# A change to a kernel

A Trainium2 kernel in Tile for eight cores. Each change is traced through the code before it is run; then its result is given, and at the end why.

## The inputs

From the reference program:

~~~python
D_MODEL = 1024
BATCH = 1
SEQ = 1024
DEPTH = 1
CONV_WIDTH = D_MODEL // 2
CONV_KERNEL = 31
N_HEADS = 8
HEAD_DIM = 64
ATT_WIDTH = N_HEADS * HEAD_DIM
N_BRANCH = 2
D_FF = -(-8 * D_MODEL // (3 * 256)) * 256
IN_COLS = 2 * CONV_WIDTH + 3 * ATT_WIDTH + N_BRANCH * D_MODEL
Q_BLOCK = 128
EPS = 1e-6
kernel_name = "hybrid_conformer_stickbreaking_block"
_drawn_inputs = setup_float32
def setup_float32(seed: int = 0) -> dict:
    key = jax.random.key(0)
    ks = jax.random.split(key, 20)
    D = D_MODEL
    return {
        "x": _normal(ks[0], (BATCH, SEQ, D), 1.0),
        "c": _normal(ks[1], (BATCH, D), 1.0),
        "ada_w": _normal(ks[2], (DEPTH, D, 6 * D), D ** -0.5),
        "ada_b": _normal(ks[3], (DEPTH, 6 * D), 0.02),
        "pre_mix_g": 1.0 + _normal(ks[4], (DEPTH, D), 0.02),
        "post_mix_g": 1.0 + _normal(ks[5], (DEPTH, D), 0.02),
        "pre_ffn_g": 1.0 + _normal(ks[6], (DEPTH, D), 0.02),
        "post_ffn_g": 1.0 + _normal(ks[7], (DEPTH, D), 0.02),
        "w_in": _normal(ks[8], (DEPTH, D, IN_COLS), D ** -0.5),
        "conv_w": _normal(ks[9], (DEPTH, CONV_KERNEL, CONV_WIDTH), CONV_KERNEL ** -0.5),
        "conv_b": _normal(ks[10], (DEPTH, CONV_WIDTH), 0.02),
        "conv_ln_g": 1.0 + _normal(ks[11], (DEPTH, CONV_WIDTH), 0.02),
        "conv_ln_b": _normal(ks[12], (DEPTH, CONV_WIDTH), 0.02),
        "w_conv_out": _normal(ks[13], (DEPTH, CONV_WIDTH, D), CONV_WIDTH ** -0.5),
        "w_att_out": _normal(ks[14], (DEPTH, ATT_WIDTH, D), ATT_WIDTH ** -0.5),
        "w_o": _normal(ks[15], (DEPTH, D, D), D ** -0.5),
        "w_ffn_in": _normal(ks[16], (DEPTH, D, 2 * D_FF), D ** -0.5),
        "w_ffn_out": _normal(ks[17], (DEPTH, D_FF, D), D_FF ** -0.5),
    }
def setup_float32(seed=0):
    import zlib
    import numpy as np
    out = dict(_drawn_inputs(seed))
    spreads = {}
    factors = {'pre_mix_g': 4.644,
     'post_mix_g': 4.761,
     'pre_ffn_g': 4.712,
     'post_ffn_g': 23.298,
     'conv_b': 6.61,
     'conv_ln_g': 25.892,
     'conv_ln_b': 26.178}
    for name, (base, spread) in spreads.items():
        noise = np.random.default_rng([zlib.crc32(name.encode()), seed]).standard_normal(out[name].shape)
        drawn = base * np.exp(spread * noise) if base else spread * noise
        out[name] = __import__('jax').numpy.asarray(drawn.astype(out[name].dtype))
    for name, factor in factors.items():
        out[name] = (out[name] * factor).astype(out[name].dtype)
    return out
def setup_inputs():
    return {k: jnp.asarray(v).astype(jnp.bfloat16) for k, v in setup_float32(0).items()}
~~~

## The kernel

This version passes the check below. Lines that stand in the diff are not repeated here, as marked.

~~~python
from contextlib import ExitStack
from concourse import bass, mybir
from concourse.alu_op_type import AluOpType as ALU
from concourse.masks import make_identity
AF = mybir.ActivationFunctionType
BF = mybir.dt.bfloat16
F32 = mybir.dt.float32
I32 = mybir.dt.int32
# ... lines 9 to 16 stand in the diff
    pe, dve, act, pool_e, sp = nc.tensor, nc.vector, nc.scalar, nc.gpsimd, nc.sync
    SYNC = mybir.DependencyInfo(mybir.DependencyClass.Sync, mybir.DependencyReason.DATA)
    sb = es.enter_context(tc.sbuf_pool(name="sb", bufs=1))
    ps = es.enter_context(tc.psum_pool(name="ps", bufs=1))
    def T(name, shape, dt=BF, pool=None, **kw):
# ... lines 22 to 37 stand in the diff
    def bc(dst, src, **kw):
        i = nsem[0]
        nsem[0] += 1
        inc = cc.remote_dma_broadcast_einops(dst, src, remote_sem=cc.sems[i], **kw)
# ... lines 42 to 278 stand in the diff
        p = P([128, 512], tag="sm", bufs=1)
        for d in range(2):
# ... lines 281 to 350 stand in the diff
            a = T(f"aS{m}", [128, 512], pool=lp, tag=f"aS{m}", bufs=1)
# ... lines 352 to 378 stand in the diff
~~~

## The check

Each version is built for the chip and then run in the instruction-level simulator with its race detector on. The run must end, and the outputs must be finite and agree with the reference within bounds. A version can fail by a data race, a semaphore race, a deadlock, NaN or inf, wrong values, a read of memory that it has not written, or a refusal by the build. The simulator fills memory that was never written with NaN and refuses most reads of bytes that still belong to an earlier tile. Tile gives a tile its slot at its first write; tiles of one tag take their slots in the order in which the code first writes them, while other ready work may be reordered; a deadlock over slots is found when the kernel is built.

## Change 1, to the kernel above

~~~diff
--- before.py
+++ after.py
@@ -9,8 +9,9 @@
 GR = [list(range(8))]
 EPS = 1e-6
 NEG = -239616.0
+ALLC = ("core_a", "core_b", "hbm")
 def input_shard_spec():
-    return {}
+    return {"ada_w": (None, ALLC, None), "c": (None, ALLC)}
 def kernel(tc, ins, outs):
     nc = tc.nc
     es = ExitStack()
@@ -22,16 +23,15 @@
         return (pool or sb).tile(shape, dt, name=name, **kw)
     def P(shape, dt=F32, tag="mm", bufs=4, name=None):
         return ps.tile(shape, dt, name=name or tag, tag=tag, bufs=bufs)
-    mod1 = T("mod1", [128, 8, 2], F32)
-    mod2 = T("mod2", [128, 8, 4], F32)
+    mod1 = T("mod1", [128, 8, 16], F32)
+    mod2 = T("mod2", [128, 8, 32], F32)
     hA = [T(f"hA{h}", [128, 8, 8, 64]) for h in range(2)]
     h2A = [T(f"h2A{h}", [128, 8, 8, 64]) for h in range(2)]
     gR = [[T(f"gR{h}{i}", [128, 8, 64]) for i in range(2)] for h in range(2)]
     cR = [T(f"cR{h}", [128, 4, 64]) for h in range(2)]
     oR = [T(f"oR{h}", [128, 4, 64]) for h in range(2)]
     aR = [T(f"aR{h}", [128, 22, 64]) for h in range(2)]
-    FD = [nc.dram_tensor(f"FD{h}", [8, 128, 512], BF) for h in range(2)]
-    dsts = [mod1[:], mod2[:]] + [t[:] for t in hA + h2A + cR + oR + aR] + [t[:] for g in gR for t in g] + [t[:, :, :] for t in FD]
+    dsts = [mod1[:], mod2[:]] + [t[:] for t in hA + h2A + cR + oR + aR] + [t[:] for g in gR for t in g]
     NS = 24
     cc = es.enter_context(tc.collective(replica_groups=GR, shared_outs=dsts, sems=NS))
     nsem = [0]
@@ -42,237 +42,366 @@
         cc.wait_inc(cc.sems[i], inc, acquire=[dst])
     early = tc.sbuf_pool(name="early", bufs=1)
     ep = early.__enter__()
+    es.enter_context(tc.manual_schedule())
+    warm = T("warm", [128, 512])
+    dve.memset(warm[:], 0.0)
+    act.activation(warm[:, 0:1], warm[:, 0:1], AF.Sigmoid)
+    c1 = T("c1", [1, 128])
+    sp.dma_start(out=c1[:], in_=ins["c"][:, :])
+    ada1 = T("ada1", [128, 2048], pool=ep)
+    sp.dma_start(out=ada1[:], in_=ins["ada_w"][0][:, 0:2048])
     pid = sp.partition_id()
-    c8 = T("c8", [8, 128])
-    sp.dma_start(out=c8[:], in_=ins["c"][0].rearrange("(k p) -> k p", p=128))
-    ada1 = T("ada1", [128, 8, 256], pool=ep)
-    sp.dma_start(out=ada1[:], in_=ins["ada_w"][0].rearrange("(k p) c -> p k c", p=128)[:, :, bass.ds(pid * 256, 256)])
-    xh = [T(f"xh{h}", [128, 512]) for h in range(2)]
-    for h in range(2):
-        for d in range(2):
-            sp.dma_start(out=xh[h][64 * d:64 * d + 64, :], in_=ins["x"][0][bass.ds(pid * 64 + h * 512, 64), d * 512:(d + 1) * 512])
+    xh = T("xh", [128, 2, 512])
+    for d in range(2):
+        sp.dma_start(out=xh[64 * d:64 * d + 64], in_=ins["x"][0].rearrange("(h t) c -> t h c", h=2)[bass.ds(pid * 64, 64), :, d * 512:(d + 1) * 512])
     prm = T("prm", [128, 128])
     dve.memset(prm[:], 0.0)
-    sp.dma_start(out=prm[0:48, :], in_=ins["ada_b"][0].rearrange("(k p) -> k p", p=128))
+    act.dma_start(out=prm[0:48, :], in_=ins["ada_b"][0].rearrange("(k p) -> k p", p=128))
     for i, n in enumerate(["pre_mix_g", "post_mix_g", "pre_ffn_g", "post_ffn_g"]):
-        sp.dma_start(out=prm[48 + 8 * i:56 + 8 * i, :], in_=ins[n][0].rearrange("(k p) -> k p", p=128))
+        act.dma_start(out=prm[48 + 8 * i:56 + 8 * i, :], in_=ins[n][0].rearrange("(k p) -> k p", p=128))
     W = ins["w_in"][0].rearrange("(k p) c -> p k c", p=128)
     wi = T("wi", [128, 8, 576], pool=ep)
-    for i, base in ((0, 1024), (1, 1536), (2, 2048), (3, 0), (4, 512)):
-        sp.dma_start(out=wi[:, :, 64 * i:64 * i + 64], in_=W[:, :, bass.ds(pid * 64 + base, 64)])
-    for i, base in enumerate((2560, 3584)):
-        sp.dma_start(out=wi[:, :, 320 + 128 * i:448 + 128 * i], in_=W[:, :, bass.ds(pid * 128 + base, 128)])
-    for i, n in enumerate(["conv_ln_g", "conv_ln_b"]):
-        for f in range(4):
-            sp.dma_start(out=prm[80 + 4 * i + f:81 + 4 * i + f, :].rearrange("o (r p) -> o r p", r=8),
-                         in_=ins[n].rearrange("o (r f p) -> o f r p", f=4, p=16)[:, f])
-    for i in range(2):
-        sp.dma_start(out=prm[88:89, 64 * i:64 * i + 64], in_=ins["conv_b"][0:1, bass.ds(pid * 64, 64)])
-    cw = T("cw", [16, 2, 64])
-    dve.memset(cw[:], 0.0)
-    sp.dma_start(out=cw[0:15], in_=ins["conv_w"][0].rearrange("t c -> t c")[0:30].rearrange("(i two) c -> i two c", two=2)[:, :, bass.ds(pid * 64, 64)])
-    sp.dma_start(out=cw[15:16, 0, :], in_=ins["conv_w"][0][30:31, bass.ds(pid * 64, 64)])
-    ada2 = T("ada2", [128, 8, 512], pool=ep)
+    WSEG = ((1024, 64, 0), (1536, 64, 64), (2048, 64, 128), (0, 64, 192), (512, 64, 256), (2560, 128, 320), (3584, 128, 448))
+    def load_w(i):
+        base, n, o = WSEG[i]
+        return sp.dma_start(out=wi[:, :, o:o + n], in_=W[:, :, bass.ds(pid * n + base, n)])
+    def gate(dma, key):
+        tc.add_manual_dep(dma.ins, marks[key].ins.name, SYNC, reason="pace")
+    marks = {}
     ident = T("ident", [128, 128])
     make_identity(nc, ident[:])
-    identf = T("identf", [64, 64], F32)
-    dve.tensor_copy(identf[:], ident[0:64, 0:64])
+    mask = T("mask", [128, 128])
+    pool_e.memset(mask[:], NEG)
+    pool_e.affine_select(out=mask[:], in_=mask[:], compare_op=ALU.is_ge, fill=0.0, base=0, pattern=[[1, 128]], channel_multiplier=-1)
     id2 = T("id2", [128, 64])
     dve.tensor_tensor(id2[:], ident[:, 0:64], ident[:, 64:128], ALU.add)
     pairM = T("pairM", [128, 2, 64], F32)
     dve.tensor_copy(pairM[:], id2[:].unsqueeze(1).to_broadcast([128, 2, 64]))
-    zer = T("zer", [128, 1024])
-    dve.memset(zer[:], 0.0)
-    mask = T("mask", [128, 128])
-    dve.memset(mask[:], NEG)
-    pool_e.affine_select(out=mask[:], in_=mask[:], compare_op=ALU.is_ge, fill=0.0, base=0, pattern=[[1, 128]], channel_multiplier=-1)
     ones = T("ones", [128, 128])
     dve.memset(ones[:], 1.0)
     onesd = T("onesd", [128, 128])
     dve.memset(onesd[:], 1.0 / 512)
-    def rsqrt_col(ss, p, n):
-        v = T("rv", [128, 1], F32, tag="rv", bufs=4)
-        w = T("rw", [128, 1], F32, tag="rw", bufs=4)
-        y = T("ry", [128, 1], F32, tag="ry", bufs=4)
-        t = T("rt", [128, 1], F32, tag="rt", bufs=4)
-        dve.tensor_scalar(v[:p], ss, 1.0 / n, EPS, ALU.mult, ALU.add)
-        dve.tensor_scalar(w[:p], v[:p], -0.5, 0.0, ALU.mult, ALU.add)
-        dve.tensor_scalar(y[:p].bitcast(I32), v[:p].bitcast(I32), -0.5, 1597463007.0, ALU.mult, ALU.add)
+    identf = T("identf", [64, 64], F32)
+    pool_e.tensor_copy(identf[:], ident[0:64, 0:64])
+    zer = T("zer", [128, 1024])
+    pool_e.memset(zer[:], 0.0)
+    U2 = T("U2", [128, 1056])
+    pool_e.memset(U2[:], 0.0)
+    Rb = [T(f"Rb{i}", [128, 1032]) for i in range(2)]
+    for r in Rb:
+        pool_e.memset(r[:], 1.0)
+    def rsqrt_cols(ss, p, n, m=1):
+        w = T("rw", [128, 2], F32, tag="rw", bufs=4)
+        y = T("ry", [128, 2], F32, tag="ry", bufs=4)
+        t = T("rt", [128, 2], F32, tag="rt", bufs=4)
+        w, y, t = w[:p, 0:m], y[:p, 0:m], t[:p, 0:m]
+        dve.tensor_scalar(w, ss, -0.5 / n, -0.5 * EPS, ALU.mult, ALU.add)
+        dve.tensor_scalar(y.bitcast(I32), w.bitcast(I32), -0.5, 519526879.0, ALU.mult, ALU.add)
         for _ in range(2):
-            dve.scalar_tensor_tensor(t[:p], y[:p], w[:p], y[:p], ALU.mult, ALU.mult)
-            dve.scalar_tensor_tensor(y[:p], t[:p], 1.5, y[:p], ALU.add, ALU.mult)
+            if m == 1:
+                dve.scalar_tensor_tensor(t, y, w, y, ALU.mult, ALU.mult)
+            else:
+                dve.tensor_tensor(t, y, y, ALU.mult)
+                dve.tensor_tensor(t, t, w, ALU.mult)
+            dve.scalar_tensor_tensor(y, t, 1.5, y, ALU.add, ALU.mult)
         return y
-    junk = [T(f"junk{i}", [128, 512]) for i in range(2)]
-    jn = [0]
-    def row_rstd(src, n=1024):
-        ss = T("ss", [128, 1], F32, tag="ss", bufs=4)
-        jn[0] ^= 1
-        act.activation(junk[jn[0]][:], src, AF.Square, accum_out=ss[:])
+    junk = T("junk", [128, 512])
+    def sq_sum(src, ss):
+        act.activation(junk[:], src, AF.Square, accum_out=ss)
+    def pair_rstd(ss, m=1):
         sm = P([128, 8], tag="sm", bufs=1)
-        pe.matmul(sm[:, 0:1], lhsT=pairM[:].rearrange("p a b -> p (a b)"), rhs=ss[:], start=True, stop=True)
-        return rsqrt_col(sm[:, 0:1], 128, n)
-    def to_T(xs, A, B, dst):
+        pe.matmul(sm[:, 0:m], lhsT=pairM[:].rearrange("p a b -> p (a b)"), rhs=ss, start=True, stop=True)
+        return rsqrt_cols(sm[:, 0:m], 128, 1024, m)
+    def to_T(xs):
         tr = P([128, 4, 2, 64], BF, tag="tr", bufs=1)
         for kk in range(4):
             pe.transpose(tr[:, kk].rearrange("p d t -> p (d t)"), xs[:, kk * 128:(kk + 1) * 128], ident[:])
-        tmp = T("tTmp", [128, 2, 4, 64], F32, tag="tTmp", bufs=1)
-        dve.tensor_tensor(tmp[:], tr[:].rearrange("p k d t -> p d k t"),
+        return tr
+    def affine_T(tr, A, B, dst):
+        tmp = T("tTmp", [128, 2, 4, 64], tag="tTmp", bufs=1)
+        dve.tensor_tensor(tmp[:], tr.rearrange("p k d t -> p d k t"),
                           A.rearrange("p (d k) -> p d k", d=2).unsqueeze(3).to_broadcast([128, 2, 4, 64]), ALU.mult)
-        dve.tensor_tensor(dst.rearrange("p (d k) t -> p d k t", d=2), tmp[:],
-                          B.rearrange("p (d k) -> p d k", d=2).unsqueeze(3).to_broadcast([128, 2, 4, 64]), ALU.add)
-    cps = P([128, 8], BF, tag="sm", bufs=1)
-    pe.transpose(cps[:], c8[:], ident[0:8, 0:8])
-    csg = T("csg", [128, 8], F32)
-    act.activation(csg[:], cps[:], AF.Sigmoid)
-    cT = T("cT", [128, 8])
-    dve.tensor_tensor(cT[:], cps[:], csg[:], ALU.mult)
+        return dve.tensor_tensor(dst.rearrange("p (d k) t -> p d k t", d=2), tmp[:],
+                                 B.rearrange("p (d k) -> p d k", d=2).unsqueeze(3).to_broadcast([128, 2, 4, 64]), ALU.add)
+    cps = P([128, 2], BF, tag="sm", bufs=1)
+    pe.transpose(cps[:, 0:1], c1[:], ident[0:1, 0:1])
+    csg = T("csg", [128, 1], F32)
+    act.activation(csg[:], cps[:, 0:1], AF.Sigmoid)
+    cT = T("cT", [128, 1])
+    dve.tensor_tensor(cT[:], cps[:, 0:1], csg[:], ALU.mult)
     def modvec(ada, nch, dst, nm):
-        mp = P([128, 8], tag="sm", bufs=1)
+        mp = P([128, 32], tag="sm", bufs=1)
         for j in range(nch):
-            for k in range(8):
-                pe.matmul(mp[:, j:j + 1], lhsT=ada[:, k, j * 128:(j + 1) * 128], rhs=cT[:, k:k + 1], start=k == 0, stop=k == 7)
+            pe.matmul(mp[:, j:j + 1], lhsT=ada[:, j * 128:(j + 1) * 128], rhs=cT[:], start=True, stop=True)
         m = T(nm, [128, nch], F32)
-        dve.tensor_copy(m[:], mp[:, 0:nch])
+        marks[nm] = dve.tensor_copy(m[:], mp[:, 0:nch])
         bc(dst[:], m[:], repeat="R p f -> S p R f")
-    modvec(ada1, 2, mod1, "mo1")
-    xs1 = []
+    def modsum(src, o, n):
+        dve.tensor_reduce(md[:, o:o + n], src[:].rearrange("p r m -> p m r"), mybir.AxisListType.X, ALU.add)
+        dve.tensor_tensor(md[:, o:o + n], md[:, o:o + n], pT[:, o:o + n], ALU.add)
+    modvec(ada1, 16, mod1, "mo1")
+    load_w(0)
+    load_w(1)
+    pps = P([128, 128], BF, tag="ys", bufs=1)
+    pe.transpose(pps[:], prm[:], ident[:])
+    pT = T("pT", [128, 96], F32)
+    dve.tensor_copy(pT[:], pps[:, 0:96])
+    ssx = T("ssx", [128, 2], F32)
     for h in range(2):
-        rs = row_rstd(xh[h][:])
+        sq_sum(xh[:, h, :], ssx[:, h:h + 1])
+    rs = pair_rstd(ssx[:], 2)
+    trx = []
+    for h in range(2):
         xs = T(f"xs1{h}", [128, 512], pool=ep)
-        dve.tensor_scalar(xs[:], xh[h][:], rs[:], 0.0, ALU.mult, ALU.add)
-        xs1.append(xs)
-    pps = P([128, 128], BF, tag="sm", bufs=1)
-    pe.transpose(pps[:], prm[:], ident[:])
-    pT = T("pT", [128, 128], F32)
-    dve.tensor_copy(pT[:], pps[:])
+        dve.tensor_scalar(xs[:], xh[:, h, :], rs[:, h:h + 1], 0.0, ALU.mult, ALU.add)
+        tr = to_T(xs)
+        t = T(f"xT{h}", [128, 4, 2, 64], pool=ep)
+        act.activation(t[:], tr[:], AF.Copy)
+        trx.append(t)
+    for i in (2, 3, 4):
+        gate(load_w(i), "mo1")
     md = T("md", [128, 48], F32)
-    dve.tensor_tensor(md[:, 0:16], mod1[:].rearrange("p r j -> p (r j)"), pT[:, 0:16], ALU.add)
+    modsum(mod1, 0, 16)
     A1 = T("A1", [128, 8], F32)
     dve.scalar_tensor_tensor(A1[:], md[:, 8:16], 1.0, pT[:, 48:56], ALU.add, ALU.mult)
     for h in range(2):
         ht = T(f"hT{h}", [128, 8, 64])
-        to_T(xs1[h][:], A1[:], md[:, 0:8], ht[:])
+        marks["hT", h] = affine_T(trx[h][:], A1[:], md[:, 0:8], ht[:])
         bc(hA[h][:], ht[:], repeat="R p k t -> S p R k t")
-    cwp = P([128, 16], BF, tag="sm", bufs=1)
-    pe.transpose(cwp[:], cw[:].rearrange("i a c -> i (a c)"), ident[0:16, 0:16])
-    cwT = T("cwT", [128, 16])
+    for i in (5, 6):
+        gate(load_w(i), ("hT", 1))
+    pr2 = T("pr2", [16, 128])
+    dve.memset(pr2[:], 0.0)
+    for i, n in enumerate(["conv_ln_g", "conv_ln_b"]):
+        for f in range(4):
+            act.dma_start(out=pr2[4 * i + f:4 * i + f + 1, :].rearrange("o (r p) -> o r p", r=8),
+                          in_=ins[n].rearrange("o (r f p) -> o f r p", f=4, p=16)[:, f])
+    for i in range(2):
+        sp.dma_start(out=pr2[8:9, 64 * i:64 * i + 64], in_=ins["conv_b"][0:1, bass.ds(pid * 64, 64)])
+    cw = T("cw", [16, 2, 64])
+    dve.memset(cw[:], 0.0)
+    sp.dma_start(out=cw[0:15], in_=ins["conv_w"][0][0:30].rearrange("(i two) c -> i two c", two=2)[:, :, bass.ds(pid * 64, 64)])
+    sp.dma_start(out=cw[15:16, 0, :], in_=ins["conv_w"][0][30:31, bass.ds(pid * 64, 64)])
+    wps = P([128, 512], bufs=2)
+    for i in range(9):
+        w_ = pe.matmul(wps[:], lhsT=warm[:, 0:128], rhs=warm[:], start=True, stop=True)
+        if i == 0:
+            gate(w_, ("hT", 0))
+    cwp = P([128, 32], BF, tag="sm", bufs=1)
+    pe.transpose(cwp[:, 0:16], cw[:].rearrange("i a c -> i (a c)"), ident[0:16, 0:16])
+    pe.transpose(cwp[:, 16:32], pr2[:], ident[0:16, 0:16])
+    cwT = T("cwT", [128, 32])
     dve.tensor_copy(cwT[:], cwp[:])
+    cpar = T("cpar", [128, 16], F32)
+    dve.tensor_copy(cpar[:], cwp[:, 16:32])
     Dg = T("Dg", [128, 16, 64])
-    dve.tensor_tensor(Dg[:], id2[:].unsqueeze(1).to_broadcast([128, 16, 64]), cwT[:].unsqueeze(2).to_broadcast([128, 16, 64]), ALU.mult)
+    dve.tensor_tensor(Dg[:], id2[:].unsqueeze(1).to_broadcast([128, 16, 64]), cwT[:, 0:16].unsqueeze(2).to_broadcast([128, 16, 64]), ALU.mult)
+    AD = ins["ada_w"][0]
+    ada2 = T("ada2", [128, 4096], pool=ep)
+    wco = T("wco", [128, 4, 1024])
+    wao = T("wao", [128, 4, 1024])
+    wo = T("wo", [128, 8, 1024])
+    wf = T("wf", [128, 8, 704])
+    wfoA = T("wfoA", [128, 9, 1024])
+    wfo = [wfoA[:, F, :] for F in range(9)]
+    FI = ins["w_ffn_in"][0].rearrange("(k p) c -> p k c", p=128)
+    FO = ins["w_ffn_out"][0].rearrange("(r f p) c -> f r p c", f=22, p=16)
+    WO = ins["w_o"][0].rearrange("(k p) c -> p k c", p=128)
+    loads = []
+    def ld(dst, src):
+        loads.append(lambda: sp.dma_start(out=dst, in_=src))
+    for i in range(4):
+        ld(ada2[:, 1024 * i:1024 * i + 1024], AD[:, 2048 + 1024 * i:3072 + 1024 * i])
+    for t, n in ((wco, "w_conv_out"), (wao, "w_att_out")):
+        src = ins[n][0].rearrange("(r f p) c -> f r p c", f=4, p=16)
+        for f in range(4):
+            ld(t[:, f, :], src[f])
+    for k in range(8):
+        ld(wo[:, k, :], WO[:, k, :])
+    for k in range(4):
+        for i in range(2):
+            ld(wf[:, 2 * k:2 * k + 2, 352 * i:352 * i + 352], FI[:, 2 * k:2 * k + 2, bass.ds(pid * 352 + 2816 * i, 352)])
+    for F in range(9):
+        ld(wfo[F], FO[F])
+    def pace(inst, n=1):
+        for _ in range(n):
+            if loads:
+                d = loads.pop(0)()
+                tc.add_manual_dep(d.ins, inst.ins.name, SYNC, reason="pace")
     qT = T("qT", [64, 1024])
     kT = T("kT", [64, 1024])
     vt = T("vt", [128, 8, 64])
-    U2 = T("U2", [128, 1056])
-    dve.memset(U2[:], 0.0)
-    marks = {}
-    def mmK(out, h, c0, c1):
+    def mm8(out, w, c0, c1, src, n=1):
         for k in range(8):
-            i = pe.matmul(out, lhsT=wi[:, k, c0:c1], rhs=hA[h][:, :, k, :], start=k == 0, stop=k == 7)
+            i = pe.matmul(out, lhsT=w[:, k, c0:c1], rhs=src[:, :, k, :], start=k == 0, stop=k == 7)
+            if k % 4 == 3:
+                pace(i, n)
+            if k == 3:
+                yield
         return i
-    def proj_qk(h):
-        p = P([128, 512])
-        marks["qk", h] = mmK(p[:], h, 0, 128)
+    def proj_qk(h, n=1):
+        p = P([128, 512], bufs=2)
+        yield from mm8(p[:], wi, 0, 128, hA[h], n)
         act.activation(qT[:, h * 512:(h + 1) * 512], p[0:64, :], AF.Copy)
-        dve.tensor_copy(kT[:, h * 512:(h + 1) * 512], p[64:128, :])
-    def proj_v(h):
-        p = P([128, 4, 64])
+        act.activation(kT[:, h * 512:(h + 1) * 512], p[64:128, :], AF.Copy)
+        yield
+    def proj_v(h, n=1):
+        p = P([128, 4, 64], bufs=2)
         for b in range(4):
             for k in range(8):
                 for g in range(2):
                     i = pe.matmul(p[64 * g:64 * g + 64, b, :], lhsT=hA[h][:, 2 * b + g, k, :], rhs=wi[:, k, 128:192], start=k == 0, stop=k == 7)
-        marks["v", h] = i
+        pace(i, n)
         dve.tensor_copy(vt[:, 4 * h:4 * h + 4, :], p[:])
-    def proj_u(h):
-        p = P([128, 512])
-        marks["u", h] = mmK(p[:], h, 192, 320)
+    def proj_u(h, n=1):
+        p = P([128, 512], bufs=2)
+        yield from mm8(p[:], wi, 192, 320, hA[h], n)
         sg = T("usg", [64, 512], tag="usg", bufs=1)
         act.activation(sg[:], p[64:128, :], AF.Sigmoid)
         o = 30 + h * 512
         dve.tensor_tensor(U2[0:64, o:o + 512], p[0:64, :], sg[:], ALU.mult)
         dve.tensor_copy(U2[64:128, o - 1:o + 511], U2[0:64, o:o + 512])
-    def proj_g(h, i):
-        p = P([128, 512])
-        marks["g%d" % i, h] = mmK(p[:], h, 320 + 128 * i, 448 + 128 * i)
+        yield
+    def proj_g(h, i, n=1):
+        p = P([128, 512], bufs=2)
+        yield from mm8(p[:], wi, 320 + 128 * i, 448 + 128 * i, hA[h], n)
         gs = T(f"gS{h}{i}", [128, 512], pool=ep)
         act.activation(gs[:], p[:], AF.Sigmoid)
         bc(gR[h][i][:], gs[:], rearrange="R p (S t) -> S p R t", sizes=dict(t=64))
+        yield
     def conv(h):
-        p = P([128, 256], tag="ys", bufs=1)
+        p = P([128, 256], bufs=2)
         for i in range(16):
             for g in range(2):
                 c0 = h * 512 + g * 256 + 2 * i
-                pe.matmul(p[64 * g:64 * g + 64, :], lhsT=Dg[:, i, :], rhs=U2[:, c0:c0 + 256], start=i == 0, stop=i == 15)
+                m = pe.matmul(p[64 * g:64 * g + 64, :], lhsT=Dg[:, i, :], rhs=U2[:, c0:c0 + 256], start=i == 0, stop=i == 15)
+        pace(m, 2)
         cs = T("cS", [64, 512], tag="cS", bufs=2)
         for g in range(2):
-            dve.tensor_scalar(cs[:, g * 256:(g + 1) * 256], p[64 * g:64 * g + 64, :], pT[64 * g:64 * g + 64, 88:89], 0.0, ALU.add, ALU.add)
+            act.activation(cs[:, g * 256:(g + 1) * 256], p[64 * g:64 * g + 64, :], AF.Identity, bias=cpar[64 * g:64 * g + 64, 8:9])
         bc(cR[h][:], cs[:], rearrange="R (f p) (S t) -> S (R p) f t", sizes=dict(p=16, t=64))
-    Rb = [T(f"Rb{i}", [128, 1032]) for i in range(2)]
-    for r in Rb:
-        dve.memset(r[:], 1.0)
-    def attention(h):
-        o = P([64, 512], tag="o2", bufs=1)
-        for b in range(4 * h, 4 * h + 4):
-            L = (b + 1) * 128
-            nb = T("nb", [128, 1024], F32, tag="nb", bufs=2)
-            be = T("be", [128, 1024], tag="be", bufs=2)
-            for s0 in range(0, L, 512):
-                w = min(512, L - s0)
-                z = P([128, 512])
-                last = s0 + w == L
-                pe.matmul(z[:, 0:w], lhsT=qT[:, b * 128:(b + 1) * 128], rhs=kT[:, s0:s0 + w], start=True, stop=not last)
-                if last:
-                    pe.matmul(z[:, w - 128:w], lhsT=ident[:], rhs=mask[:], start=False, stop=True)
-                act.activation(nb[:, s0:s0 + w], z[:, 0:w], AF.Sigmoid, scale=-0.125)
-                act.activation(be[:, s0:s0 + w], z[:, 0:w], AF.Sigmoid, scale=0.125)
-            r = Rb[b % 2]
-            dve.tensor_tensor_scan(r[:, 2:L + 1][:, ::-1], nb[:, 1:L][:, ::-1], zer[:, 1:L], 1.0, ALU.mult, ALU.add)
-            dve.tensor_tensor(be[:, 0:L], be[:, 0:L], r[:, 2:L + 2], ALU.mult)
-            tr = P([128, 1024], BF, tag="tr", bufs=1)
-            for j in range(b + 1):
-                pe.transpose(tr[:, j * 128:(j + 1) * 128], be[:, j * 128:(j + 1) * 128], ident[:])
-            aT = T("aT", [128, 1024], tag="aT", bufs=2)
-            act.activation(aT[:, 0:L], tr[:, 0:L], AF.Copy)
-            for j in range(b + 1):
-                pe.matmul(o[:, (b % 4) * 128:(b % 4 + 1) * 128], lhsT=vt[:, j, :], rhs=aT[:, j * 128:(j + 1) * 128], start=j == 0, stop=j == b)
-        os_ = T("oS", [64, 512], tag="oS", bufs=2)
-        dve.tensor_copy(os_[:], o[:])
-        bc(oR[h][:], os_[:], rearrange="R (f p) (S t) -> S (R p) f t", sizes=dict(p=16, t=64))
-    def gate(dma, key):
-        tc.add_manual_dep(dma.ins, marks[key].ins.name, SYNC, reason="pace")
-    proj_qk(0)
-    proj_v(0)
-    attention(0)
-    proj_u(0)
-    conv(0)
-    proj_g(0, 0)
-    proj_g(0, 1)
-    proj_qk(1)
-    proj_v(1)
-    proj_u(1)
-    conv(1)
-    proj_g(1, 0)
-    proj_g(1, 1)
-    AD = ins["ada_w"][0].rearrange("(k p) c -> p k c", p=128)
-    gate(sp.dma_start(out=ada2[:], in_=AD[:, :, bass.ds(pid * 512 + 2048, 512)]), ("qk", 0))
-    wco = T("wco", [128, 4, 1024])
-    wao = T("wao", [128, 4, 1024])
-    for t, n, key in ((wco, "w_conv_out", ("u", 0)), (wao, "w_att_out", ("g0", 0))):
-        src = ins[n][0].rearrange("(r f p) c -> f r p c", f=4, p=16)
+    nbt, bet, aTt, ot = {}, {}, {}, {}
+    def att_z(b):
+        L = (b + 1) * 128
+        nb = T("nb", [128, 1024], F32, tag="nb", bufs=2)
+        be = T("be", [128, 1024], tag="be", bufs=2)
+        for s0 in range(0, L, 512):
+            w = min(512, L - s0)
+            z = P([128, 512], tag="z", bufs=2)
+            last = s0 + w == L
+            pe.matmul(z[:, 0:w], lhsT=qT[:, b * 128:(b + 1) * 128], rhs=kT[:, s0:s0 + w], start=True, stop=not last)
+            if last:
+                pe.matmul(z[:, w - 128:w], lhsT=ident[:], rhs=mask[:], start=False, stop=True)
+            act.activation(nb[:, s0:s0 + w], z[:, 0:w], AF.Sigmoid, scale=-0.125)
+            act.activation(be[:, s0:s0 + w], z[:, 0:w], AF.Sigmoid, scale=0.125)
+        r = Rb[b % 2]
+        dve.tensor_tensor_scan(r[:, 2:L + 1][:, ::-1], nb[:, 1:L][:, ::-1], zer[:, 1:L], 1.0, ALU.mult, ALU.add)
+        dve.tensor_tensor(be[:, 0:L], be[:, 0:L], r[:, 2:L + 2], ALU.mult)
+        bet[b] = be
+    def att_tr(b):
+        L = (b + 1) * 128
+        tr = P([128, 1024], BF, tag="tr", bufs=1)
+        for j in range(b + 1):
+            pe.transpose(tr[:, j * 128:(j + 1) * 128], bet[b][:, j * 128:(j + 1) * 128], ident[:])
+        aTt[b] = T("aT", [128, 1024], tag="aT", bufs=2)
+        act.activation(aTt[b][:, 0:L], tr[:, 0:L], AF.Copy)
+    def att_av(b):
+        h = b // 4
+        if b % 4 == 0:
+            ot[h] = P([64, 512], tag="o", bufs=1)
+        for j in range(b + 1):
+            pe.matmul(ot[h][:, (b % 4) * 128:(b % 4 + 1) * 128], lhsT=vt[:, j, :], rhs=aTt[b][:, j * 128:(j + 1) * 128], start=j == 0, stop=j == b)
+        if b % 4 == 3:
+            os_ = T("oS", [64, 512], tag="oS", bufs=2)
+            act.activation(os_[:], ot[h][:], AF.Copy)
+            bc(oR[h][:], os_[:], rearrange="R (f p) (S t) -> S (R p) f t", sizes=dict(p=16, t=64))
+    x2 = [T(f"x2{h}", [128, 512], F32) for h in range(2)]
+    ggb = []
+    def ln(h, res):
+        u = cR[h]
+        sm = P([128, 64], tag="sm", bufs=1)
         for f in range(4):
-            gate(sp.dma_start(out=t[:, f, :], in_=src[f]), key)
-    wo = T("wo", [128, 8, 1024])
-    for k in range(4):
-        gate(sp.dma_start(out=wo[:, 2 * k:2 * k + 2, :], in_=ins["w_o"][0].rearrange("(k p) c -> p k c", p=128)[:, 2 * k:2 * k + 2]),
-             ("g1", 0) if k < 2 else ("qk", 1))
-    wf = T("wf", [128, 8, 704])
-    FI = ins["w_ffn_in"][0].rearrange("(k p) c -> p k c", p=128)
-    for i in range(2):
-        gate(sp.dma_start(out=wf[:, :, 352 * i:352 * i + 352], in_=FI[:, :, bass.ds(pid * 352 + 2816 * i, 352)]), ("u", 1))
-    modvec(ada2, 4, mod2, "mo2")
-    dve.tensor_tensor(md[:, 16:48], mod2[:].rearrange("p r j -> p (r j)"), pT[:, 16:48], ALU.add)
+            pe.matmul(sm[:], lhsT=onesd[:], rhs=u[:, f, :], start=f == 0, stop=f == 3)
+        xc = T("xc", [128, 4, 64], F32, tag="xc", bufs=2)
+        dve.tensor_tensor(xc[:], u[:], sm[:].unsqueeze(1).to_broadcast([128, 4, 64]), ALU.subtract)
+        sq = T("sq", [128, 4, 64], tag="sq", bufs=1)
+        act.activation(sq[:], xc[:], AF.Square)
+        yield
+        sm = P([64, 1], tag="sm", bufs=1)
+        for f in range(4):
+            pe.matmul(sm[:], lhsT=sq[:, f, :], rhs=ones[:, 0:1], start=f == 0, stop=f == 3)
+        rs = rsqrt_cols(sm[:], 64, 512)
+        yield
+        sm = P([128, 64], tag="sm", bufs=1)
+        pe.matmul(sm[:], lhsT=rs.to_broadcast([64, 128]), rhs=identf[:], start=True, stop=True)
+        dve.tensor_tensor(xc[:], xc[:], sm[:].unsqueeze(1).to_broadcast([128, 4, 64]), ALU.mult)
+        yl = T("yl", [128, 4, 64], tag="yl", bufs=1)
+        for f in range(4):
+            dve.tensor_scalar(yl[:, f, :], xc[:, f, :], cpar[:, f:f + 1], cpar[:, 4 + f:5 + f], ALU.mult, ALU.add)
+        sg = T("ysg", [128, 4, 64], tag="ysg", bufs=1)
+        act.activation(sg[:], yl[:], AF.Sigmoid)
+        uc = T("uc", [128, 4, 64], tag="uc", bufs=2)
+        dve.tensor_tensor(uc[:], yl[:], sg[:], ALU.mult)
+        res.append(uc)
+        yield
+    def branch(h, i, wt, r, res):
+        p = P([128, 8, 64], tag="ys", bufs=1)
+        for m in range(8):
+            for f in range(4):
+                j = pe.matmul(p[:, m, :], lhsT=wt[:, f, m * 128:(m + 1) * 128], rhs=r[:, f, :], start=f == 0, stop=f == 3)
+            if m == 3:
+                yield
+        pace(j)
+        m_ = T(f"mg{i}", [128, 8, 64], tag=f"mg{i}", bufs=2)
+        dve.tensor_tensor(m_[:], p[:], gR[h][i][:], ALU.mult)
+        res.append(m_)
+        yield
+    def ystage(h, mm):
+        mg = T("mg", [128, 8, 64], tag="mg", bufs=1)
+        dve.tensor_tensor(mg[:], mm[0][:], mm[1][:], ALU.add)
+        yo = P([128, 512], tag="ys", bufs=1)
+        for k in range(8):
+            for d in range(2):
+                j = pe.matmul(yo[64 * d:64 * d + 64, :], lhsT=mg[:, k, :], rhs=wo[:, k, d * 512:(d + 1) * 512], start=k == 0, stop=k == 7)
+        pace(j)
+        ss = T("ss", [128, 1], F32, tag="ss", bufs=4)
+        sq_sum(yo[:], ss[:])
+        yield
+        rs = pair_rstd(ss[:])
+        dve.scalar_tensor_tensor(x2[h][:], yo[:], rs, ggb[0][:], ALU.mult, ALU.mult)
+        dve.tensor_tensor(x2[h][:], x2[h][:], xh[:, h, :], ALU.add)
+        ss = T("ss", [128, 1], F32, tag="ss", bufs=4)
+        sq_sum(x2[h][:], ss[:])
+        yield
+        rs = pair_rstd(ss[:])
+        xs = T("xs2", [128, 512], tag="xs2", bufs=1)
+        dve.tensor_scalar(xs[:], x2[h][:], rs, 0.0, ALU.mult, ALU.add)
+        yield
+        tr = to_T(xs)
+        ht = T(f"h2T{h}", [128, 8, 64])
+        affine_T(tr[:], A2[:], md[:, 24:32], ht[:])
+        bc(h2A[h][:], ht[:], repeat="R p k t -> S p R k t")
+        yield
+    def go(*gs):
+        for g in gs:
+            if callable(g):
+                g()
+            elif isinstance(g, tuple):
+                g[0](*g[1:])
+            else:
+                next(g, None)
+    qk0, u0, ga0, gb0 = proj_qk(0, 1), proj_u(0, 2), proj_g(0, 0, 2), proj_g(0, 1, 2)
+    qk1, u1, ga1, gb1 = proj_qk(1, 1), proj_u(1), proj_g(1, 0), proj_g(1, 1)
+    ucs, mgs = [[], []], [[], []]
+    L0, L1 = ln(0, ucs[0]), ln(1, ucs[1])
+    go(qk0, qk0, (proj_v, 0), (att_z, 0), (att_z, 1), u0, u0, (att_z, 2), (att_tr, 0), (att_tr, 1))
+    go(ga0, (att_z, 3), ga0, (att_av, 0), (att_av, 1), (conv, 0), (att_tr, 2), gb0, (att_tr, 3), gb0, (att_av, 2))
+    modvec(ada2, 32, mod2, "mo2")
+    go((att_av, 3))
+    go(qk1, qk1, L0, (proj_v, 1), (att_z, 4), L0, u1, L0, u1)
+    modsum(mod2, 16, 32)
     A2 = T("A2", [128, 8], F32)
     dve.scalar_tensor_tensor(A2[:], md[:, 32:40], 1.0, pT[:, 64:72], ALU.add, ALU.mult)
-    ggb = []
     for i, (m0, g0) in enumerate(((16, 56), (40, 72))):
         g = T(f"gg{i}", [128, 8])
         dve.tensor_tensor(g[:], md[:, m0:m0 + 8], pT[:, g0:g0 + 8], ALU.mult)
@@ -281,70 +410,29 @@
             for kk in range(4):
                 pe.matmul(p[64 * d:64 * d + 64, kk * 128:(kk + 1) * 128], lhsT=g[:, 4 * d + kk:4 * d + kk + 1].to_broadcast([128, 64]), rhs=ident[:], start=True, stop=True)
         gb = T(f"ggb{i}", [128, 512])
-        dve.tensor_copy(gb[:], p[:])
+        act.activation(gb[:], p[:], AF.Copy)
         ggb.append(gb)
+    yc0 = branch(0, 0, wco, ucs[0][0], mgs[0])
+    ya0 = branch(0, 1, wao, oR[0], mgs[0])
+    go(yc0, (att_z, 5), yc0, (att_tr, 4), ya0, ya0, (att_av, 4))
+    Y0 = ystage(0, mgs[0])
+    go((conv, 1), (att_z, 6), Y0, (att_tr, 5), ga1, Y0, (att_av, 5), ga1, L1, Y0, (att_z, 7), (att_tr, 6), gb1, L1, Y0, (att_av, 6), gb1, L1)
+    yc1 = branch(1, 0, wco, ucs[1][0], mgs[1])
+    go(yc1, yc1, (att_tr, 7))
     early.__exit__(None, None, None)
     lp = es.enter_context(tc.sbuf_pool(name="late", bufs=1, reuse_waits="tile"))
-    wfoA = T("wfoA", [128, 11, 1024])
-    wfoB = T("wfoB", [128, 11, 1024], pool=lp)
-    wfo = [(wfoA if F < 11 else wfoB)[:, F if F < 11 else F - 11, :] for F in range(22)]
-    FO = ins["w_ffn_out"][0].rearrange("(r f p) c -> f r p c", f=22, p=16)
-    for F in range(11):
-        gate(sp.dma_start(out=wfo[F], in_=FO[F]), ("g1", 1))
-    x2 = [T(f"x2{h}", [128, 512], F32) for h in range(2)]
-    def ystage(h):
-        u = cR[h]
-        sm = P([128, 3, 64], tag="ys", bufs=1)
-        for f in range(4):
-            pe.matmul(sm[:, 0, :], lhsT=onesd[:], rhs=u[:, f, :], start=f == 0, stop=f == 3)
-        xc = T("xc", [128, 4, 64], F32, tag="xc", bufs=1)
-        dve.tensor_tensor(xc[:], u[:], sm[:, 0, :].unsqueeze(1).to_broadcast([128, 4, 64]), ALU.subtract)
-        sq = T("sq", [128, 4, 64], tag="sq", bufs=1)
-        act.activation(sq[:], xc[:], AF.Square)
-        for f in range(4):
-            pe.matmul(sm[0:64, 1, 0:1], lhsT=sq[:, f, :], rhs=ones[:, 0:1], start=f == 0, stop=f == 3)
-        rs = rsqrt_col(sm[0:64, 1, 0:1], 64, 512)
-        pe.matmul(sm[:, 2, :], lhsT=rs[0:64, :].to_broadcast([64, 128]), rhs=identf[:], start=True, stop=True)
-        dve.tensor_tensor(xc[:], xc[:], sm[:, 2, :].unsqueeze(1).to_broadcast([128, 4, 64]), ALU.mult)
-        yl = T("yl", [128, 4, 64], F32, tag="yl", bufs=1)
-        for f in range(4):
-            dve.tensor_scalar(yl[:, f, :], xc[:, f, :], pT[:, 80 + f:81 + f], pT[:, 84 + f:85 + f], ALU.mult, ALU.add)
-        sg = T("ysg", [128, 4, 64], F32, tag="ysg", bufs=1)
-        act.activation(sg[:], yl[:], AF.Sigmoid)
-        uc = T("uc", [128, 4, 64], tag="uc", bufs=1)
-        dve.tensor_tensor(uc[:], yl[:], sg[:], ALU.mult)
-        mm = []
-        for i, (wt, r) in enumerate(((wco, uc), (wao, oR[h]))):
-            p = P([128, 8, 64])
-            for m in range(8):
-                for f in range(4):
-                    pe.matmul(p[:, m, :], lhsT=wt[:, f, m * 128:(m + 1) * 128], rhs=r[:, f, :], start=f == 0, stop=f == 3)
-            m_ = T(f"mg{i}", [128, 8, 64], tag=f"mg{i}", bufs=1)
-            dve.tensor_tensor(m_[:], p[:], gR[h][i][:], ALU.mult)
-            mm.append(m_)
-        mg = T("mg", [128, 8, 64], tag="mg", bufs=1)
-        dve.tensor_tensor(mg[:], mm[0][:], mm[1][:], ALU.add)
-        yo = P([128, 512], tag="ys", bufs=1)
-        for k in range(8):
-            for d in range(2):
-                marks["y", h] = pe.matmul(yo[64 * d:64 * d + 64, :], lhsT=mg[:, k, :], rhs=wo[:, k, d * 512:(d + 1) * 512], start=k == 0, stop=k == 7)
-        rs = row_rstd(yo[:])
-        dve.scalar_tensor_tensor(x2[h][:], yo[:], rs[:], ggb[0][:], ALU.mult, ALU.mult)
-        dve.tensor_tensor(x2[h][:], x2[h][:], xh[h][:], ALU.add)
-        rs = row_rstd(x2[h][:])
-        xs = T("xs2", [128, 512], tag="xs2", bufs=1)
-        dve.tensor_scalar(xs[:], x2[h][:], rs[:], 0.0, ALU.mult, ALU.add)
-        ht = T(f"h2T{h}", [128, 8, 64])
-        to_T(xs[:], A2[:], md[:, 24:32], ht[:])
-        bc(h2A[h][:], ht[:], repeat="R p k t -> S p R k t")
+    wfoB = T("wfoB", [128, 13, 1024], pool=lp)
+    for F in range(9, 22):
+        wfo.append(wfoB[:, F - 9, :])
+        ld(wfo[F], FO[F])
+    go((att_av, 7))
     def ffn_in(h):
         for m, M in enumerate((128, 128, 96)):
-            pg = P([128, 512])
-            for k in range(8):
-                pe.matmul(pg[0:M, :], lhsT=wf[:, k, m * 128:m * 128 + M], rhs=h2A[h][:, :, k, :], start=k == 0, stop=k == 7)
-            pu = P([128, 512])
-            for k in range(8):
-                marks["f%d" % m, h] = pe.matmul(pu[0:M, :], lhsT=wf[:, k, 352 + m * 128:352 + m * 128 + M], rhs=h2A[h][:, :, k, :], start=k == 0, stop=k == 7)
+            pg = P([128, 512], bufs=2)
+            yield from mm8(pg[0:M, :], wf, m * 128, m * 128 + M, h2A[h])
+            yield
+            pu = P([128, 512], tag="z", bufs=2)
+            yield from mm8(pu[0:M, :], wf, 352 + m * 128, 352 + m * 128 + M, h2A[h])
             sg = T("fsg", [128, 512], tag="fsg", bufs=2)
             act.activation(sg[0:M], pg[0:M, :], AF.Sigmoid)
             dve.tensor_tensor(sg[0:M], pg[0:M, :], sg[0:M], ALU.mult)
@@ -352,27 +440,33 @@
             dve.tensor_tensor(a[0:M], pu[0:M, :], sg[0:M], ALU.mult)
             nf = M // 16
             bc(aR[h][:, 8 * m:8 * m + nf, :], a[0:M], rearrange="R (f p) (S t) -> S (R p) f t", sizes=dict(p=16, t=64))
+            yield
     def ffn_out(h):
-        y = P([128, 512])
+        y = P([128, 512], tag="o", bufs=1)
         for F in range(22):
             for d in range(2):
                 pe.matmul(y[64 * d:64 * d + 64, :], lhsT=aR[h][:, F, :], rhs=wfo[F][:, d * 512:(d + 1) * 512], start=F == 0, stop=F == 21)
-        rs = row_rstd(y[:])
+            if F in (7, 15):
+                yield
+        ss = T("ss", [128, 1], F32, tag="ss", bufs=4)
+        sq_sum(y[:], ss[:])
+        yield
+        rs = pair_rstd(ss[:])
         t = T("fo", [128, 512], F32, tag="fo", bufs=1)
-        dve.scalar_tensor_tensor(t[:], y[:], rs[:], ggb[1][:], ALU.mult, ALU.mult)
+        dve.scalar_tensor_tensor(t[:], y[:], rs, ggb[1][:], ALU.mult, ALU.mult)
         fs = T("fs", [128, 512], tag="fs", bufs=2)
         dve.tensor_tensor(fs[:], t[:], x2[h][:], ALU.add)
-        bc(FD[h][:, :, :], fs[:], repeat="R p f -> S R p f")
-        dst = outs[0][0].rearrange("(h r j) (d c) -> h d r j c", h=2, r=8, d=2)
+        F_ = hA[h][:].rearrange("p r k t -> p r (k t)")
+        bc(F_, fs[:], repeat="R p f -> S p R f")
+        dst = outs[0][0].rearrange("(h r j) (d c) -> h d j r c", h=2, r=8, d=2)
         for d in range(2):
-            sp.dma_start(out=dst[h, d], in_=FD[h][:, 64 * d:64 * d + 64, :])
-    ystage(0)
-    attention(1)
-    for F in range(11, 22):
-        gate(sp.dma_start(out=wfo[F], in_=FO[F]), ("y", 0))
-    ffn_in(0)
-    ystage(1)
-    ffn_out(0)
-    ffn_in(1)
-    ffn_out(1)
+            sp.dma_start(out=dst[h, d], in_=F_[64 * d:64 * d + 64])
+        yield
+    ya1 = branch(1, 1, wao, oR[1], mgs[1])
+    f0, f1 = ffn_in(0), ffn_in(1)
+    go(f0, f0, ya1, ya1, f0, f0)
+    Y1 = ystage(1, mgs[1])
+    go(Y1, f0, f0, Y1, f0, f0, Y1, f0, f0, Y1, f0, f0)
+    o0, o1 = ffn_out(0), ffn_out(1)
+    go(o0, o0, o0, f1, o0, *[f1] * 11, o1, o1, o1, o1)
     es.close()
~~~

### Trace

1. The hunks, in order.
 - Spec: `ada_w` is row-sharded over eight cores (128 rows each) and `c` to 128 columns each.
 - `mod1`, `mod2` grow to 16 and 32 values per sender. `FD` goes away and its place in `dsts` with it.
 - Preamble: `manual_schedule`, `c1` [1,128], `ada1` [128,2048], merged `xh`, parameter rows split into `prm` and `pr2`, memsets moved to `pool_e`.
 - New `rsqrt_cols`, `pair_rstd`, `modvec`, `modsum`. PSUM tags are sm, tr, ys, mm, z, o.
 - Weight DMAs go into a list `loads`, popped by `pace`. Projections, attention, LN, branch and FFN become pieces or generators, ordered by `go`.
 - `wfoA` shrinks from 11 to 9 blocks and `wfoB` grows from 11 to 13.
 - The final broadcast lands in `hA[h]` instead of `FD[h]`.

2. Modulation. Each core multiplies its 128 rows by its own slice of silu(c), one matmul per column with `start=True, stop=True`. `bc` spreads `m` [128,16] or [128,32] into `dst` [128,8,nch]. `modsum` views it as `p m r` and reduces over the eight senders, giving 16 and 32 columns. The column order j = 0..15 then 16..47 matches `pT[:, o:o + n]`. The sum over cores replaces the sum over k, so this closes.

3. `rsqrt_cols`. The seed now reads the bits of w = -v/2. As int32 these are bits(v) - 2^31 - 2^23. Times -0.5 that adds 1073741824 + 4194304, and with 519526879 the total is 1597463007, the old constant. The Newton step is unchanged. Closed.

4. PSUM banks. sm 1, tr 1, ys 1, mm 2, z 2, o 1 make 8. Every mm call names `bufs=2`, and `y` in `ffn_out` uses tag o. The Trainium skill gives 8 banks per partition, so the total fits. No `pool_e` instruction names a PSUM tile.

5. Semaphores. Calls of `bc`: mod 2, hA 2, gR 4, cR 2, oR 2, h2A 2, aR 6, final 2, which is 22 of `NS = 24`. Each takes its own `cc.sems[i]`, so the increments of two different calls never meet in one wait.

6. Does a remote write of `hA[h]` at the end overtake a local read of `hA[h]`? The sender's `fs` needs `aR[h]` from all cores. A core's `aR[h]` follows its `h2A[h]`, which needs every core's gR, cR and oR for that half. Those are made from the outputs of `proj_g`, `proj_u`, `proj_qk` and `proj_v`, the only readers of `hA[h]`. The chain orders every read before the remote write. Closed.

7. Slots of `be`, `bufs=2`. The first `go` runs `(att_z, 0), (att_z, 1), u0, u0, (att_z, 2), (att_tr, 0)`. `be` of block 2 takes the slot that `att_tr(0)` still reads. Is this a cycle? ACT waits to write `be` 2 until PE has transposed block 0. On PE, block 2's z matmul comes first; it needs a z bank, which ACT frees by reading blocks 0 and 1. The transposes of block 0 then need only the DVE product of block 0. PE does not wait on ACT's new write, so per-engine order has no cycle. A builder placing instructions in one global order under `manual_schedule` would find no free slot; the printed lines do not decide which it does. Later, `att_z(3)` follows `att_tr(1)`, `att_z(6)` follows `att_tr(4)`, and `att_z(7)` follows `att_tr(5)`, so at most two are alive.

8. Is each weight loaded before it is read? The list holds ada2 0-3, wco 4-7, wao 8-11, wo 12-19, wf 20-27, wfo F=0..8 as 28-36, then F=9..21 as 37-49: 50 entries. Only `pace` pops it; no line flushes the rest.
 - `mm8` paces at k=3 and k=7, so each `next` of a projection pops n.
 - First `go`: qk0 1, 2; proj_v 3; u0 (n=2) 5, 7.
 - Second `go`: ga0 9, 11; conv 13; gb0 15, 17. `modvec(ada2, ...)` needs 4, so it is covered.
 - Third: qk1 18, 19; proj_v 20; u1 21, 22.
 - `yc0` 23 (wco needs 8), `ya0` 24 (wao needs 12).
 - `conv` 26, Y0's first step 27 (wo needs 20), ga1 28, 29; gb1 30, 31; yc1 32. At 32 wf (28) is complete.

9. After the append of 13: `go(f0, f0, ya1, ya1, f0, f0)` gives 34, then 35, then 37. The Y1 line pops 38 at the first Y1 and one for each of eight f0 steps, ending at 46. f0 has 12 steps with 12 pops in all (three m, two `mm8` each, two pops per `mm8`), which agrees.

10. So 46 loads exist, indices 0..45, when `go(o0, o0, o0, f1, o0, ...)` starts. Index 45 is F = 45 - 28 = 17. `ffn_out` yields at `if F in (7, 15)`: step one is F=0..7, step two 8..15, step three 16..21. `ffn_out` itself calls no `pace`. The third `o0` comes before the first `f1`, so its matmuls read `wfo[18]` to `wfo[21]`, that is `wfoB[:, 9..12, :]`, with no load traced.
 Only f1's first four steps pop 46..49, after that read. Tile can order those DMAs only behind the earlier read of the same bytes, so the weights never arrive in time for half 0. Under `manual_schedule` or any legal reordering the read still precedes the write in the code.

11. What do those bytes hold? `wfoB` takes its slot at F=9's load. The early pool holds ada1 4096, wi 9216, xs1 2048, xT 2048, ada2 8192 and gS 4096, which is 29696 bytes. The late pool is 13 × 2048 plus three aS of 1024, also 29696 bytes. If the late pool reuses the closed pool's region, as `reuse_waits="tile"` suggests, the four unloaded blocks (8192 bytes) hold an earlier tile's data, a read the simulator refuses. Were they fresh memory, they would be unwritten. Either way the read is of bytes this tile never received.

12. Half 1 is fine: f1's twelve steps empty the list before `o1`, and `o1`'s blocks are all loaded.

13. Weighing. The missing loads for F=18..21 before the third step of `o0` hold on every schedule. The slot question of step 7 is only possible, though a build stop there would come earlier. The forecast is a refused read of memory not written by its tile.

Verdict before the run: it reads memory that it has not written, or goes out of bounds (chance of passing: 4 in 100).

### Result

The version read memory that it had not written, or went out of bounds.

~~~text
concourse.bass_interp.WorkerFailure: Worker process crashed during simulation: 1 (exit code 1), 2 (exit code 1), 6 (exit code 1), 8 (exit code 1)
Worker 1 raised RuntimeError: Attempt to read data for sbuf tensor wfoB_1134 (id: 144) accessed memory that's potentially conflicting with
- ada2_295 (line 23, id: 63)
(The other workers' errors are in this exception's `raised`, and on stderr.)
~~~

## Trying a fix

Step 10 found this fault. The `wfoB` read in the message is the third `o0` step reading blocks F = 18 to 21, whose loads are not yet issued; those bytes still belong to `ada2`. A repair must pop four more loads before that step; `ystage`, run twice, can supply them.

~~~diff
--- before.py
+++ after.py
@@ -364,5 +364,5 @@
             for d in range(2):
                 j = pe.matmul(yo[64 * d:64 * d + 64, :], lhsT=mg[:, k, :], rhs=wo[:, k, d * 512:(d + 1) * 512], start=k == 0, stop=k == 7)
-        pace(j)
+        pace(j, 3)
         ss = T("ss", [128, 1], F32, tag="ss", bufs=4)
         sq_sum(yo[:], ss[:])
~~~

Each `ystage` pops two more loads, so 34 are issued before the 13 late ones are appended and exactly 50 when `f0` ends. No early pop meets an empty list, every `wfoB` block is written before `o0`, and no space is added. The remaining risk is what the crash hid: the final broadcast into `hA`, the output DMA, or accuracy with the new bfloat16 temporaries. Steps 6 and 12 hold, so a pass is more likely. Chance of passing: 80 in 100.

The patched version passed the check.

The run confirms that four more pops before `ffn_out(0)` close the fault; the patched version was not run on a chip. It cures the fault: all 50 loads are now issued before `ffn_out(0)` starts, where 46 were. It gives up some of the pacing: each `ystage` pops two loads more at one matmul, the loads after them come earlier in the issue order, and `f1` finds the list empty; the `mm8` calls of `ffn_in` could have popped more instead. The cause's "those bytes still belong to `ada2`" is too wide: the message names a conflict with `ada2`, not the owner of all four blocks.

## Why change 1 failed

The deciding rule, from the code, is that a load must be traced before its reader, and a load is issued only when `pace` pops it. A chip would be harmed (not run): stale early-pool bytes, `ada2`'s among them, would serve as FFN weights for half 0. The kernel before the change issued every `wfo` load unconditionally, ahead of `ffn_out(0)`.

The trace in hindsight. Steps 8 to 10 decided it, and they hold on recount. Step 6 is false in "the only readers of `hA[h]`": the output DMAs read it too through `F_`, after the final broadcast, so its ordering argument stands. Step 1 lists `modvec` as new, but the kernel before the change already had it and the diff only rewrites it; nothing turns on this.

Step 7's open doubt about a build stop over the `be` slots is settled: the build succeeded, since the simulator ran. The patched version keeps that order and passed. Step 11 guessed that the late pool reuses the early region; the message naming `ada2` confirms the overlap, while the exact offsets are not printed. Its two totals of 29696 bytes recount correctly.

To carry over. When weight loads are moved into a queue popped by pacing calls, count the pops up to each consumer in the issue order and compare with the index of the last block it reads.
